# A change to a kernel

A Trainium2 kernel in raw Bass. Each change is traced through the code before it is run; then its result is given, and at the end why.

## The inputs

From the reference program:

~~~python
D_MODEL = 1024
BATCH = 1
SEQ = 512
DEPTH = 1
DEC_BATCH = 8
DEC_SEQ = 1
PAST_LEN = 4096
PAGE_SIZE = 128
D_CONV = D_MODEL
CONV_K = 31
GLA_HEADS = 4
GLA_DK = D_MODEL // 2
GLA_DV = D_MODEL
GLA_HK = GLA_DK // GLA_HEADS
GLA_HV = GLA_DV // GLA_HEADS
GLA_RANK = 16
GLA_TAU = 16.0
GLA_CHUNK = 64
D_FF = ((8 * D_MODEL // 3 + 255) // 256) * 256
N_ADA = 9
EPS = 1e-6
IN_SPLITS = (D_CONV, D_CONV, GLA_DK, GLA_DK, GLA_DV, GLA_DV, GLA_RANK, D_MODEL, D_MODEL)
N_IN = sum(IN_SPLITS)
kernel_name = 'hybrid_conformer_gla_decoder_step'
_drawn_inputs = setup_inputs
def setup_inputs(seed: int = 0) -> dict:
    key = jax.random.key(seed)
    ks = jax.random.split(key, 40)
    def nrm(k, shape, scale):
        return jax.random.normal(k, shape, dtype=jnp.float32) * scale
    def gain(k, shape):
        return 1.0 + nrm(k, shape, 0.02)
    L = DEPTH
    return {
        'x_prompt': nrm(ks[0], (BATCH, SEQ, D_MODEL), 1.0),
        'x_sample': nrm(ks[1], (DEC_BATCH, DEC_SEQ, D_MODEL), 1.0),
        'c_prompt': nrm(ks[2], (BATCH, D_MODEL), 1.0),
        'c_sample': nrm(ks[3], (DEC_BATCH, D_MODEL), 1.0),
        'state_conv': nrm(ks[4], (L, DEC_BATCH, CONV_K - 1, D_CONV), 0.5),
        'state_gla': nrm(ks[5], (L, DEC_BATCH, GLA_HEADS, GLA_HK, GLA_HV), 0.5),
        'w_ada': nrm(ks[6], (L, D_MODEL, N_ADA * D_MODEL), 0.5 * D_MODEL ** -0.5),
        'b_ada': nrm(ks[7], (L, N_ADA * D_MODEL), 0.01),
        'norm_ffn1': gain(ks[8], (L, D_MODEL)),
        'ffn1_gate': nrm(ks[9], (L, D_MODEL, D_FF), D_MODEL ** -0.5),
        'ffn1_up': nrm(ks[10], (L, D_MODEL, D_FF), D_MODEL ** -0.5),
        'ffn1_down': nrm(ks[11], (L, D_FF, D_MODEL), D_FF ** -0.5),
        'norm_mix': gain(ks[12], (L, D_MODEL)),
        'w_in': nrm(ks[13], (L, D_MODEL, N_IN), D_MODEL ** -0.5),
        'conv_w': nrm(ks[14], (L, CONV_K, D_CONV), CONV_K ** -0.5),
        'conv_b': nrm(ks[15], (L, D_CONV), 0.02),
        'conv_ln_g': gain(ks[16], (L, D_CONV)),
        'conv_ln_b': nrm(ks[17], (L, D_CONV), 0.02),
        'w_conv_out': nrm(ks[18], (L, D_CONV, D_MODEL), D_CONV ** -0.5),
        'w_alpha': nrm(ks[19], (L, GLA_RANK, GLA_DK), GLA_RANK ** -0.5),
        'b_alpha': nrm(ks[20], (L, GLA_DK), 0.1),
        'gla_norm': gain(ks[21], (L, GLA_DV)),
        'w_gla_out': nrm(ks[22], (L, GLA_DV, D_MODEL), GLA_DV ** -0.5),
        'w_out': nrm(ks[23], (L, D_MODEL, D_MODEL), D_MODEL ** -0.5),
        'norm_ffn2': gain(ks[24], (L, D_MODEL)),
        'ffn2_gate': nrm(ks[25], (L, D_MODEL, D_FF), D_MODEL ** -0.5),
        'ffn2_up': nrm(ks[26], (L, D_MODEL, D_FF), D_MODEL ** -0.5),
        'ffn2_down': nrm(ks[27], (L, D_FF, D_MODEL), D_FF ** -0.5),
        'norm_final': gain(ks[28], (D_MODEL,)),
        'w_ada_final': nrm(ks[29], (D_MODEL, 2 * D_MODEL), 0.5 * D_MODEL ** -0.5),
        'b_ada_final': nrm(ks[30], (2 * D_MODEL,), 0.01),
    }
def setup_inputs(seed=0):
    import zlib
    import numpy as np
    out = dict(_drawn_inputs(seed))
    spreads = {}
    factors = {'norm_ffn1': 8.0,
     'conv_b': 8.0,
     'conv_ln_g': 64.0,
     'conv_ln_b': 64.0,
     'gla_norm': 64.0,
     'norm_ffn2': 22.698,
     'norm_final': 7.582,
     'b_ada_final': 4.214}
    for name, (base, spread) in spreads.items():
        noise = np.random.default_rng([zlib.crc32(name.encode()), seed]).standard_normal(out[name].shape)
        drawn = base * np.exp(spread * noise) if base else spread * noise
        out[name] = __import__('jax').numpy.asarray(drawn.astype(out[name].dtype))
    for name, factor in factors.items():
        out[name] = (out[name] * factor).astype(out[name].dtype)
    return out
~~~

## The kernel

This version passes the check below. Parts that the changes do not touch are left out, as marked.

~~~python
from contextlib import ExitStack
import numpy as np
import concourse.bass as bass
from concourse import mybir
F32 = mybir.dt.float32
F32R = mybir.dt.float32r
BF16 = mybir.dt.bfloat16
U16 = mybir.dt.uint16
ALU = mybir.AluOpType
ACT = mybir.ActivationFunctionType
AX_X = mybir.AxisListType.X
P = 128
D = 1024
KT = D // P
NP = 512
NS = 8
N = NP + NS
HALF = N // 2
# ... lines 19 to 27 left out
EPS = 1e-6
# ... lines 29 to 32 left out
VECS = ["norm_ffn1", "norm_mix", "norm_ffn2", "norm_final", "conv_b", "conv_ln_g", "conv_ln_b",
        "gla_norm", "b_alpha"]
VROW = {name: 8 * j for j, name in enumerate(VECS)}
NVEC = 8 * 8 + 4
# ... lines 37 to 42 stand in the diff
NADA = 88
(SH1, SC1, GT1, SH2, SC2, GT2, SH3, SC3, GT3, SHF, SCF) = range(11)
class Lin:
    def __init__(self, base, per=0, i=None):
        self.base, self.per, self.i = base, per, i
    def __add__(self, k):
        return Lin(self.base + k, self.per, self.i)
    def half(self):
        return Lin(self.base // 2, self.per // 2, self.i)
    def value(self, mul=1, add=0):
        v = self.base * mul + add
        return v if self.i is None else self.i * (self.per * mul) + v
class Chain:
# ... lines 56 to 66 left out
    def wait(self, back=0):
        self.eng.wait_ge(self.sem, self.n.value(add=-back))
    def link(self, ins):
        self.mark(ins)
        self.wait()
# ... lines 72 to 77 left out
ADA_SLABS = NADA // 2
# ... lines 79 to 91 left out
def decoder_step(nc, a, o):
    at, UNITS = plan()
    A = {k: v for k, v in a.items()}
    with ExitStack() as ctx:
        def sb(name, shape, dt=F32):
            return ctx.enter_context(nc.sbuf_tensor(name, shape, dt))
# ... lines 98 to 105 left out
        def sem(name):
            return ctx.enter_context(nc.semaphore(name))
# ... lines 108 to 142 left out
        xtok, convs, vtok, ytok, o_lo = overlay(
            ("xtok", [P, 4, D], F32), ("convs", [P, 2 * D + KT * NS * TAPS], F32),
            ("vtok", [P, NC, D], F32), ("ytok", [P, 4, D], F32), ("o_lo", [P, KT, N], F32R))
        rows, wa1, o_hi, u = overlay(("rows", [P, 2 * D + 4 * P], F32), ("wa1", [P, 2, KT, 256], F32R),
# ... lines 147 to 152 left out
        sg = sb("sg", [P, 4, N])
        mod = sb("mod", [P, NADA, 10])
        vt = sb("vt", [P, NVEC + NADA])
# ... lines 156 to 168 left out
        vs, km = x_rows[:, 0:D], x_rows[:, D:2 * D].rearrange("p (b n) -> p b n", b=NS)
        x_rows_d = nc.dram_tensor("x_rows_d", [NS, 4 * N], F32, kind="Internal").ap()
        ysrow = d[0:NS, 0:2, :].rearrange("p a n -> p (a n)")[:, 0:D]
        crow = rows[0:9, 0:D]
        xsrow = rows[0:NS, D:2 * D]
        vrow = rows[0:NVEC, 2 * D:2 * D + P]
        brow = rows[0:NADA, 2 * D + P:2 * D + 2 * P]
        cwrow = rows[0:TAPS * 4, 2 * D + 2 * P:2 * D + 4 * P].rearrange("p (g n) -> p g n", g=2)
        srow = convs[0:120, 0:2 * D].rearrange("p (g n) -> p g n", g=2)
# ... lines 178 to 185 left out
        pu = [ctx.enter_context(nc.psum_tensor(f"pu{p}", [P, 2, 512], F32)) for p in range(2)]
        pg = ctx.enter_context(nc.psum_tensor("pg", [P, 4, 512], F32))
# ... lines 188 to 202 left out
        s_sq, s_sqf, s_ss = sem("square_ready"), sem("square_added"), sem("sums_in_psum")
        s_root, s_rstd, s_xn = sem("root_ready"), sem("rstd_ready"), sem("x_times_rstd")
# ... lines 205 to 241 left out
        def halves(v):
            return v.rearrange("p (e n) -> p e n", e=2)
        @block.sync
        def _(sp):
# ... lines 246 to 248 left out
            def load(n, slot, src, k=KT):
                if n.i is not None or n.base >= 4:
                    sp.wait_ge(s_lo, n.value(add=-2))
                    sp.sem_inc(s_free, 1)
                sp.dma_start(raw[:, slot, 0:k, :], src).then_inc(s_raw[slot], 16)
# ... lines 254 to 290 left out
        def _(pool):
            def ada_load(m, w, c):
                pool.wait_ge(s_wal, m.value(add=-5))
                pool.sem_inc(s_afree, 1)
# ... lines 295 to 314 left out
            nc.gpsimd.memset(eps[:], EPS).then_inc(s_const, 1)
# ... lines 316 to 346 left out
            for g in range(2):
                pool.dma_start(convs[0:120, g * D:(g + 1) * D], rows_st[g]).then_inc(s_ld["st"], 16)
# ... lines 349 to 356 left out
            pool.dma_start(o["conv_p"][0, 0], flat(sg[:])[0:TAPS - 1, 0:D]).then_inc(s_cst, 16)
            pool.dma_start(o["conv_s"][0, :, TAPS - 2, :], flat(sg[:])[TAPS - 1:TAPS - 1 + NS, 0:D]
# ... lines 359 to 382 left out
        def _(pe):
            mm = nc.tensor.matmul
            def weights_and_psum(n, p):
                pe.wait_ge(s_lo, n.value(add=1))
                if n.i is not None or n.base >= 2:
                    pe.wait_ge(s_evac[p], n.half().value())
            def unit(n, p, hi, lo, k_tiles=KT, ready=None, done=1):
                weights_and_psum(n, p)
                for k in range(k_tiles):
                    if ready is not None:
# ... lines 393 to 397 left out
                    for j, (w, m) in enumerate(((w_hi, hi), (w_hi, lo), (w_lo, hi))):
                        for e in range(2):
                            last = mm(pu[p][:, e, 0:HALF], w[p][:, k, :], m[:, k, e * HALF:(e + 1) * HALF],
                                      start=(k == 0 and j == 0), stop=(k == k_tiles - 1 and j == 2))
                last.then_inc(s_done, done)
            def unit_pair(n, hi, lo, s, v, between=None):
                for p in range(2):
                    weights_and_psum(n + p, p)
                for k in range(KT):
                    pe.wait_ge(s, v + k + 1)
                    if k == 1 and between is not None:
                        between()
                    for p in range(2):
                        for j, (w, m) in enumerate(((w_hi, hi), (w_hi, lo), (w_lo, hi))):
                            for e in range(2):
                                last = mm(pu[p][:, e, 0:HALF], w[p][:, k, :], m[:, k, e * HALF:(e + 1) * HALF],
# ... lines 414 to 425 left out
            def ada_transpose(m):
                slot = m.base % 2
                if m.i is not None or m.base >= 2:
                    pe.wait_ge(s_mod, m.value(add=-1))
                pe.wait_ge(s_ar, m.value(1, 1))
                for e in range(2):
# ... lines 432 to 445 stand in the diff
                rows_ps = pg[:, 2 + i % 2, 0:256]
                if i in SPLIT_AT:
# ... lines 448 to 454 left out
                else:
                    src, s_loaded, v = first_slot(i)
                    pe.wait_ge(s_te, 1)
                    pe.wait_ge(s_loaded, v)
                    for k in range(KT):
                        last = mm(rows_ps[0:10], c_f[:, k, :], src[:, k, :], start=(k == 0), stop=(k == KT - 1))
# ... lines 461 to 481 left out
            for t in range(KT):
                if t >= 4:
                    pe.wait_ge(s_td if t % 2 else s_te, (2 + t // 2 - 2) if t % 2 == 0 else t // 2 - 1)
                for c in range(4):
                    last = nc.tensor.transpose(pu[t % 4 // 2][:, t % 2, c * P:(c + 1) * P],
# ... lines 487 to 495 left out
            nc.tensor.transpose(pg[:, 1, 0:NVEC], vrow, ident[0:NVEC, 0:NVEC])
            nc.tensor.transpose(pg[:, 1, NVEC:NVEC + NADA], brow, ident[0:NADA, 0:NADA])
# ... lines 498 to 503 left out
            pe.wait_ge(s_td, 6)
            first_transpose(0)
# ... lines 506 to 513 stand in the diff
            def rest():
                first_transpose(ADA0 - 1)
                pe.wait_ge(s_const, CONSTS)
            def ffn(which):
# ... lines 518 to 520 left out
                for g in range(3):
                    n0 = at[f"up{which}_{g}"]
                    for i, k in bodies(pe, GROUPS[g] // 2, g == 0):
                        if g == 0 and i is None:
                            unit_pair(Lin(n0), h_hi, h_lo, s_h, (which - 1) * 3 * KT, rest if which == 1 else None)
                        for c in range(4):
                            if g or i is not None or c >= 2:
# ... lines 528 to 537 left out
            norm_sums(1)
            ada(Lin(ADA_SLABS - 2))
            ada(Lin(ADA_SLABS - 1))
            def state_transposes(t0):
                pe.wait_ge(s_ld["st"], 32)
                pe.wait_ge(s_rstd, 2)
# ... lines 544 to 547 left out
            def transpose_state(t):
                for g in range(2):
                    last = nc.tensor.transpose(pg[:, t % 4, g * 120:(g + 1) * 120],
                                               convs[0:120, g * D + t * P:g * D + (t + 1) * P], ident[0:120, 0:120])
                last.then_inc(s_cvt, 1)
            for i, k in bodies(pe, 4, 1):
                if i is None:
                    unit_pair(Lin(at["conv"]), h_hi, h_lo, s_h, KT)
                    pe.wait_ge(s_rstd, 2)
# ... lines 557 to 559 left out
                for c in range(4):
                    if i is not None or c >= 2:
                        unit(Lin(at["conv"] + 4 * k + c, 4, i), c % 2, h_hi, h_lo)
                    if i is None and c >= 2:
# ... lines 564 to 574 left out
            def logits(h):
# ... lines 576 to 582 left out
                for e in range(2):
                    last = mm(pg[:, b + e, 0:HALF], walpha[:, h * DK:(h + 1) * DK],
                              alr[:, e * HALF:(e + 1) * HALF], start=True, stop=True)
                last.then_inc(s_lg, 1)
            for i, k in bodies(pe, 2, 1):
                for c in range(4):
                    unit(Lin(at["qk"] + 4 * k + c, 4, i), c % 2, h_hi, h_lo)
                    if i is None and c == 0:
                        u_tails()
                    if i is None and c in (1, 2):
# ... lines 593 to 595 left out
            def v_transposes(i, k, e):
                for p in range(2):
                    pe.wait_ge(s_evac[p], Lin(at["v"] + 4 * k + 2 * e, 4, i).half().value(add=1))
                if i is not None or e:
# ... lines 600 to 612 left out
            def gram(h, l, rhs=None):
# ... lines 614 to 616 left out
                for c in range(NC):
                    m = M_[:, l % 2, c * CH:(c + 1) * CH]
                    last = mm(pg[:, l % 2, c * CH:(c + 1) * CH], m,
                              m if rhs is None else rhs[:, c * CH:(c + 1) * CH], start=True, stop=True)
# ... lines 621 to 690 left out
            sums(sg[:, 2, :]).then_inc(s_ss, 1)
            norm_sums(2)
            def o_sums(h):
                pe.wait_ge(s_osq, h + 1)
                pe.wait_ge(s_rstd, 3)
                if h >= 2:
                    pe.wait_ge(s_or, h - 1)
                for e in range(2):
                    for t in range(2):
                        last = mm(pg[:, 2 * (h % 2) + e, 0:HALF], ones[:],
                                  work_t[:, 2 * h + t, e * HALF:(e + 1) * HALF], start=(t == 0), stop=(t == 1))
                last.then_inc(s_os, 1)
            for i, k in bodies(pe, 2, 1):
                for c in range(4):
                    if i is None and c in (0, 2):
# ... lines 706 to 714 left out
            norm_sums(3)
            ffn(2)
            norm_sums(4)
            pe.wait_ge(s_ys, 1)
            for t in range(KT):
                last = nc.tensor.transpose(pu[0][0:NS, t // 4, (t % 4) * P:(t % 4 + 1) * P], x[:, t, NP:N], ident[:])
# ... lines 721 to 729 left out
        def _(act):
            af = nc.scalar.activation
            chain = Chain(act, s_ac)
# ... lines 733 to 740 left out
            def ada_split(m):
                act.wait_ge(s_ad, m.value(add=-1))
                src, s_loaded, v = ada_slot(m)
                act.wait_ge(s_loaded, v)
                nc.scalar.copy(wa[m.base % 2][:, 0], src).then_inc(s_wah, 1)
            def first_split(j):
# ... lines 747 to 751 left out
                src, s_loaded, v = first_slot(i)
                act.wait_ge(s_loaded, v)
                nc.scalar.copy(wa[j % 2][:, 0], src).then_inc(s_wah, 1)
# ... lines 755 to 761 left out
            def ada_rows(m):
                slot = m.base % 2
                if m.i is not None or m.base >= 2:
# ... lines 765 to 767 left out
            def psum(p):
                return pu[p][:, :, 0:HALF]
            def square(q, t, src, s=None, v=0):
                if t.i is not None or t.base >= 2:
                    act.wait_ge(s_sqf, t.value(add=KT * q - 1))
# ... lines 773 to 782 stand in the diff
                    full = sg[:, t % 2, 0:NP]
                    af(full, full, ACT.Identity, bias=mod[:, 8 * sh + t, 0:1], scale=mod[:, 8 * sc + t, 0:1]
                       ).then_inc(s_hf, 1)
# ... lines 786 to 793 left out
            for name in VECS:
                v = A[name] if name == "norm_final" else A[name][0]
                r = v.shape[0] // P
                act.dma_start(vrow[VROW[name]:VROW[name] + r, :], v.rearrange("(r n) -> r n", n=P)
# ... lines 798 to 803 left out
            act.wait_ge(s_cf, 1)
            act.wait_ge(s_tp, 1)
            af(c_f[:, :, 0:9], pg[:, 0, 0:80].rearrange("p (t n) -> p t n", n=10)[:, :, 0:9], ACT.Silu
# ... lines 807 to 812 stand in the diff
            first_split(0)
            first_rows(0)
            act.wait_ge(s_te, 5)
            act.wait_ge(s_td, 5)
            for t in range(0, 4):
                square(0, Lin(t), x)
            first_rows(1)
            for t in range(4, KT):
# ... lines 821 to 827 stand in the diff
            first_split(3)
            first_rows(5)
            modulate(0, SC1, SH1, range(0, 2))
# ... lines 831 to 838 left out
            def ffn(which):
# ... lines 840 to 843 left out
                for g in range(3):
                    n0 = at[f"up{which}_{g}"]
                    a0 = (which - 1) * (FF // P) + sum(GROUPS[:g])
                    for i, k0 in bodies(act, GROUPS[g] // 2, n0 == 0):
                        for c in range(4):
# ... lines 849 to 851 left out
                            if c < 2:
                                act.wait_ge(s_a, hidden(HIDDEN0))
                                af(halves(sg[:, c, :]), psum(c), ACT.Silu).then_inc(s_evac[c], 1)
                            else:
                                act.wait_ge(s_evac[c % 2], n.half().value(1, 1))
                                nc.scalar.copy(tile(f_hi, Lin(2 * k0 + c - 2, 2, i).value()), sg[:, c - 2, :]
                                               ).then_inc(s_ahi, 1)
# ... lines 859 to 864 stand in the diff
                            square((1, 4)[which - 1], Lin(c), x, s_x, (2, 6)[which - 1] * KT)
                    else:
                        with act.Fori(0, 2) as i:
                            for c in range(4):
# ... lines 869 to 875 stand in the diff
            def conv_units(i, n0, per):
                for c in range(4):
                    n = Lin(n0 + c, per, i)
                    step(n)
                    if c < 2:
                        if i is not None:
                            act.wait_ge(s_evac[c], n.half().value())
                        af(halves(sg[:, c, :]), psum(c), ACT.Sigmoid).then_inc(s_evac[c], 1)
                    elif i is None:
# ... lines 885 to 894 left out
            for e in (1, 0):
                nc.scalar.copy(alr[:, e * HALF:(e + 1) * HALF], pu[0][0:RANK, e, 0:HALF]).then_inc(s_evac[e], 2)
            for c in range(2):
                act.wait_ge(s_raw[1], Lin(n).half().half().value(16, 16))
                act.sem_inc(s_hi, 1)
# ... lines 900 to 902 left out
            def z_out(h):
                act.wait_ge(s_lg, h + 1)
                b = 2 * (h % 2)
                af(halves(lb[:, h, :]), pg[:, b:b + 2, 0:HALF], ACT.Identity,
                   bias=vt[:, VROW["b_alpha"] + h:VROW["b_alpha"] + h + 1]).then_inc(s_z, 1)
            def log1p(heads):
                for h in heads:
                    act.wait_ge(s_az, h + 1)
                    w = sg[:, 2 + h % 2, :]
                    chain.mark(af(w, w, ACT.Exp, scale=-1.0))
                chain.wait()
# ... lines 914 to 916 left out
            for i, k in bodies(act, 2, 1):
                for c in range(4):
                    step(Lin(at["qk"] + 4 * k + c, 4, i))
                    af(halves(tile(qk, Lin(2 * c + k, 1, i).value())), psum(c % 2), ACT.Copy,
                       scale=DK ** -0.5 if i is None else 1.0).then_inc(s_evac[c % 2], 1)
                    if i is None:
                        if c == 0:
                            act.wait_ge(s_ct, 1)
                            nc.scalar.copy(flat(sg[:])[0:38, 0:D].rearrange("p (e n) -> p e n", e=2), pg[0:38, 0:2, :]
# ... lines 926 to 935 left out
            with act.Fori(0, 2) as i:
                for c in range(4):
                    step(Lin(at["v"] + c, 4, i))
                    nc.scalar.copy(halves(sg[:, c, :]), psum(c % 2)).then_inc(s_evac[c % 2], 1)
# ... lines 940 to 946 left out
            def gate(i, c):
# ... lines 948 to 952 left out
                t = af(halves(sg[:, j, :]), psum(p), ACT.Tanh, scale=0.5)
                t.then_inc(s_gt if c < 4 else s_evac[p], 1)
                act.wait_ge(s_evac[p], n.half().value(1, 1))
                act.dma_start(gates_d[c // 4][bass.ds(i * 4 + j, 1)].rearrange("o p n -> (o p) n"), sg[:, j, :]
                              ).then_inc(s_gsp[j], 16)
# ... lines 958 to 963 stand in the diff
                    for s in range(6):
                        gate(i, 6 * hh + s)
# ... lines 966 to 988 left out
                            act.wait_ge(s_o, h.value(2, 2))
                            nc.scalar.copy(dst[:, :, 0:NP], pg[:, 2:4, :]).then_inc(s_oe, 1)
# ... lines 991 to 1007 stand in the diff
                    act.wait_ge(s_os, j + 1)
                    af(halves(lb[:, j, :]), pg[:, b:b + 2, 0:HALF], ACT.Ln, scale=1 / DV, bias=eps[:]).then_inc(s_ol, 1)
# ... lines 1010 to 1012 left out
            for i, k in bodies(act, 2, 1):
                if i is None:
# ... lines 1015 to 1017 left out
                for c in range(4):
                    t = Lin(4 * k + c, 4, i)
                    if i is not None:
# ... lines 1021 to 1028 left out
                    act.wait_ge(s_mf, i * 4 + (c + 1))
                    nc.scalar.copy(tile(h_hi, i * 4 + c), sg[:, c % 2, :]).then_inc(s_mh, 1)
            for i, k in bodies(act, 2, 1):
# ... lines 1032 to 1041 stand in the diff
                   scale=mod[:, 8 * SCF + t, 0:1]).then_inc(s_yn, 1)
            act.wait_ge(s_yt, 1)
            nc.scalar.copy(ysrow.rearrange("p (e n) -> p e n", e=2), pu[0][0:NS, :, :]).then_inc(s_yse, 1)
        @block.vector
        def _(dve):
            V = nc.vector
            chain = Chain(dve, s_dv)
# ... lines 1049 to 1059 left out
            def psum(p):
                return pu[p][:, :, 0:HALF]
            def part(j):
                return mod[:, 8 * j:8 * j + 8, :]
            def vec(r):
                return vt[:, r:r + KT].unsqueeze(2).to_broadcast([P, KT, 10])
# ... lines 1066 to 1074 left out
            def first_out(i):
                m = FIRST[i]
                dve.wait_ge(s_at, i + 1)
                bias = vt[:, NVEC + 2 * m:NVEC + 2 * m + 2].unsqueeze(2).to_broadcast([P, 2, 10])
                V.tensor_tensor(mod[:, 2 * m:2 * m + 2, :], pg[:, i % 2, 0:20].rearrange("p (t c) -> p t c", t=2),
                                bias, ALU.add).then_inc(s_mod, 1)
                if i % 2:
                    dve.wait_ge(s_mod, i + 1)
                    sc = mod[:, 8 * SC1 + i - 1:8 * SC1 + i + 1, :]
                    gain = vt[:, VROW["norm_ffn1"] + i - 1:VROW["norm_ffn1"] + i + 1].unsqueeze(2).to_broadcast([P, 2, 10])
                    chain.link(V.scalar_tensor_tensor(sc, sc, 1.0, gain, ALU.add, ALU.mult))
            def ada_out(m):
                dve.wait_ge(s_at, m.value(1, 1))
                bias = vt[:, bass.ds(m.value(2, NVEC), 2)].unsqueeze(2).to_broadcast([P, 2, 10])
# ... lines 1089 to 1091 left out
            def scale_of(j, gain):
                dve.wait_ge(s_mod, 4 * j + 4)
                chain.link(V.scalar_tensor_tensor(part(j), part(j), 1.0, vec(VROW[gain]), ALU.add, ALU.mult))
            def gate_of(j):
                dve.wait_ge(s_mod, 4 * j + 4)
                chain.link(V.tensor_scalar(part(j), part(j), 0.5, None, ALU.mult))
            def add_square(q, t):
                dve.wait_ge(s_sq, t.value(add=KT * q + 1))
                if t.i is None and t.base == 0:
                    V.tensor_copy(sg[:, 2, :], sg[:, 0, :]).then_inc(s_sqf, 1)
# ... lines 1102 to 1107 stand in the diff
                chain.link(V.scalar_tensor_tensor(halves(w), ps, n * EPS, halves(w), ALU.add, ALU.mult))
                chain.link(V.tensor_scalar(w, w, -0.5 / n, 1.5, ALU.mult, ALU.add))
# ... lines 1110 to 1116 stand in the diff
                        dve.wait_ge(s_h, k - 1)
                    V.tensor_tensor(sg[:, k % 2, 0:NP], x[:, k, 0:NP], sg[:, 3, 0:NP], ALU.mult).then_inc(s_xn, 1)
                two = slice(t, t + 2)
                rs = sg[:, 3, NP:N].unsqueeze(1).to_broadcast([P, 2, NS])
                chain.link(V.tensor_tensor(hs[:, two, :], x[:, two, NP:N], rs, ALU.mult))
                chain.link(V.tensor_tensor(hs[:, two, :], hs[:, two, :], part(SC1)[:, two, 1:9], ALU.mult))
                chain.link(V.tensor_tensor(hs[:, two, :], hs[:, two, :], part(SH1)[:, two, 1:9], ALU.add))
                chain.link(V.tensor_copy(h_hi[:, two, NP:N], hs[:, two, :]))
# ... lines 1125 to 1129 left out
            def modulate(j, sc, sh, final=False):
                rstd(j + 1)
                dve.wait_ge(s_rstd, j + 1)
                def samples():
                    rs = sg[:, 3, NP:N].unsqueeze(1).to_broadcast([P, KT, NS])
                    chain.link(V.tensor_tensor(hs[:], x[:, :, NP:N], rs, ALU.mult))
                    chain.link(V.tensor_tensor(hs[:], hs[:], part(sc)[:, :, 1:9], ALU.mult))
                    if final:
                        V.tensor_tensor(x[:, :, NP:N], hs[:], part(sh)[:, :, 1:9], ALU.add).then_inc(s_ys, 1)
                    else:
                        chain.link(V.tensor_tensor(hs[:], hs[:], part(sh)[:, :, 1:9], ALU.add))
                        chain.link(V.tensor_copy(h_hi[:, :, NP:N], hs[:]))
                        V.tensor_tensor(h_lo[:, :, NP:N], hs[:], h_hi[:, :, NP:N].bitcast(F32), ALU.subtract)
                def normed(t):
# ... lines 1144 to 1147 left out
                    V.tensor_tensor(sg[:, t % 2, 0:NP], x[:, t, 0:NP], sg[:, 3, 0:NP], ALU.mult).then_inc(s_xn, 1)
# ... lines 1149 to 1164 left out
            def residual(n, m, gt):
                p = n.base % 2
                g = lambda a, b: flat(mod[:, bass.ds(m + 8 * gt, 1), a:b])
                ps = pu[p]
                V.scalar_tensor_tensor(tile(x, m, 0, HALF), ps[:, 0, 0:HALF], g(0, 1), tile(x, m, 0, HALF),
                                       ALU.mult, ALU.add)
                V.scalar_tensor_tensor(tile(x, m, HALF, NP), ps[:, 1, 0:NP - HALF], g(0, 1), tile(x, m, HALF, NP),
                                       ALU.mult, ALU.add)
                V.tensor_tensor(t8[:, p, :], ps[:, 1, NP - HALF:HALF], g(1, 9), ALU.mult).then_inc(s_evac[p], 1)
# ... lines 1174 to 1179 left out
            for t in range(1, KT, 2):
                dve.wait_ge(s_tp, 2 + t)
                V.tensor_copy(x[:, t, 0:NP], pu[t % 4 // 2][:, 1, :]).then_inc(s_td, 1)
# ... lines 1183 to 1196 stand in the diff
            dve.wait_ge(s_rstd, 1)
            first_out(2)
            first_split(2)
# ... lines 1200 to 1213 left out
            def ffn(which, gt):
# ... lines 1215 to 1220 left out
                for g in range(3):
                    n0 = at[f"up{which}_{g}"]
                    a1 = a0 + sum(GROUPS[:g])
                    for i, k0 in bodies(dve, GROUPS[g] // 2, n0 == 0):
                        for c in range(4):
                            n = Lin(n0 + 4 * k0 + c, 4, i)
                            step(n)
                            if c >= 2:
# ... lines 1229 to 1231 left out
                                V.tensor_tensor(halves(s), halves(s), psum(p), ALU.mult).then_inc(s_evac[p], 1)
# ... lines 1233 to 1240 left out
                    if g == 2:
                        q = (1, 4)[which - 1]
                        for c in range(8):
                            step(Lin(n0 + c), n0 + c + 2 < UNITS)
                            residual(Lin(n0 + c), c, gt)
# ... lines 1246 to 1252 stand in the diff
                                n = Lin(n0 + c, 4, i)
                                step(n)
                                residual(n, i * 4 + c, gt)
# ... lines 1256 to 1262 left out
            chain.link(V.memset(u[:, :, 0:TAPS - 1], 0.0))
            V.memset(SC, 0.0)
            def conv_first(pair):
                for t in (2 * pair, 2 * pair + 1):
                    conv.mark(V.tensor_scalar(d[:, t, 0:NP], u[:, t, 0:NP], cw[:, t:t + 1],
                                              vt[:, VROW["conv_b"] + t:VROW["conv_b"] + t + 1], ALU.mult, ALU.add))
            def conv_taps(pair, tap, count):
                for s in range(count):
                    for t in (2 * pair, 2 * pair + 1):
                        conv.wait(back=1)
                        conv.mark(V.scalar_tensor_tensor(
                            d[:, t, 0:NP], flat(u[:, t:t + 1, bass.ds(tap + s, NP)]),
                            cw[:, bass.ds((tap + s) * KT + t, 1)], d[:, t, 0:NP], ALU.mult, ALU.add))
            def conv_units(i, n0, per, t0, taps=False):
                for c in range(4):
                    n = Lin(n0 + c, per, i)
                    step(n)
                    if c >= 2:
                        p = c % 2
                        dve.wait_ge(s_evac[p], (n + (-2)).half().value(1, 1))
                        V.tensor_tensor(halves(tile(u, t0 + p, TAPS - 1, UP)), halves(sg[:, p, :]), psum(p),
                                        ALU.mult).then_inc(s_evac[p], 1)
# ... lines 1285 to 1295 left out
            for c in range(2):
                dve.wait_ge(s_raw[1], Lin(n).half().half().value(16, 16))
                dve.wait_ge(s_hi, n + 3 + c)
                dve.sem_inc(s_lo, 1)
            for c in range(2, 4):
                step(Lin(n + c))
            def sample_conv():
# ... lines 1303 to 1305 left out
                chain.link(V.tensor_copy(sT[:, :, :, TAPS - 1], u[:, :, UP - NS:UP]))
                taps = cw[:].rearrange("p (j t) -> p t j", t=KT)
                for t in range(KT):
                    chain.mark(V.tensor_tensor(sT[:, t], sT[:, t], taps[:, t:t + 1, :].to_broadcast([P, NS, TAPS]),
                                               ALU.mult))
                chain.wait()
                for t in range(KT):
                    chain.mark(V.tensor_reduce(d[:, t, NP:N], sT[:, t], AX_X, ALU.add))
                chain.wait()
                V.tensor_tensor(d[:, :, NP:N], d[:, :, NP:N],
                                vt[:, VROW["conv_b"]:VROW["conv_b"] + KT].unsqueeze(2).to_broadcast([P, KT, NS]),
                                ALU.add).then_inc(s_cvs, 1)
            def abs_z(h):
                dve.wait_ge(s_z, h + 1)
                z = lb[:, h, :]
                V.scalar_tensor_tensor(sg[:, 2 + h % 2, :], z, -1.0, z, ALU.mult, ALU.max).then_inc(s_az, 1)
            def decay(h):
                z = lb[:, h, :]
                dve.wait_ge(s_l, h + 1)
                chain.link(V.scalar_tensor_tensor(z, z, 0.0, sg[:, 2 + h % 2, :], ALU.min, ALU.subtract))
                for c in range(NC):
                    v = lb[:, h, c * CH:(c + 1) * CH]
                    last = V.tensor_tensor_scan(v, ones[:], v, 0.0, ALU.mult, ALU.add)
# ... lines 1329 to 1366 left out
            def mix(h, l):
# ... lines 1368 to 1374 left out
                V.tensor_tensor(m[:, :, 1, :], e[:, :, 1, :], q[:, :, 1, :], ALU.mult)
                V.tensor_tensor(m[:, :, 0, :], e[:, :, 0, :], k[:, :, 0, :], ALU.mult).then_inc(s_gm, 1)
            def merge(h, l):
                if l:
                    dve.wait_ge(s_gp, h.value(8, l))
                    dve.sem_inc(s_merge, 1)
# ... lines 1381 to 1383 left out
            def sample_states(h, r):
                dve.wait_ge(s_ko, h.value(2, r + 1))
                for b in range(4):
                    j = 4 * r + b
                    V.scalar_tensor_tensor(ST[:, j, :], ST[:, j, :], EB[:, NP + j:NP + j + 1],
                                           pg[:, 2 + b // 2, (b % 2) * DV:(b % 2 + 1) * DV],
                                           ALU.mult, ALU.add).then_inc(s_sn, 1)
            with dve.Fori(0, 2) as i:
                conv.loop(i, 46)
                chain.loop(i, 5)
                for hh in range(2):
                    h = Lin(hh, 2, i)
                    for s in range(6):
# ... lines 1397 to 1399 left out
                        if c < 4:
                            dve.wait_ge(s_gt, i * 4 + (c + 1))
                            V.scalar_tensor_tensor(halves(sg[:, c, :]), halves(sg[:, c, :]), 1.0, psum(c % 2),
                                                   ALU.add, ALU.mult).then_inc(s_evac[c % 2], 1)
                        if s == 0:
# ... lines 1405 to 1410 left out
                            V.tensor_tensor(M_[:, 0, 0:NP], E_[:, 0, :], tile(qk, h.value(2, 1), 0, NP),
                                            ALU.mult).then_inc(s_gm, 1)
                            diff(h, 0)
                            diff(h, 1)
                        if s == 1:
                            dve.wait_ge(s_kt, h.value(1, 1))
                            V.tensor_tensor(QS, EB[:, 0:NP], tile(qk, h.value(2), 0, NP), ALU.mult).then_inc(s_gm, 1)
# ... lines 1418 to 1422 left out
                            V.tensor_tensor(km, ks8[:].unsqueeze(1).to_broadcast([NS, NS, DK]),
                                            ident[0:NS, 0:NS].unsqueeze(2).to_broadcast([NS, NS, DK]),
                                            ALU.mult).then_inc(s_km, 1)
                        if s == 2:
# ... lines 1427 to 1429 left out
                            for k in range(1, NC):
                                dve.wait_ge(s_S, h.value(4, k))
                                V.scalar_tensor_tensor(SB[:, k, :], SB[:, k - 1, :], EB[:, k * CH + CH - 1:(k + 1) * CH],
                                                       pg[:, 2 + k // 2, (k % 2) * DV:(k % 2 + 1) * DV],
                                                       ALU.mult, ALU.add).then_inc(s_S, 1)
# ... lines 1435 to 1447 left out
                        if s == 4:
# ... lines 1449 to 1452 left out
                            V.tensor_scalar(M_[:, 1, 0:NP], tile(qk, h.value(2, 1), 0, NP), 1.0, None, ALU.mult
                                            ).then_inc(s_gm, 1)
                            merge(h, 5)
                        if s == 5:
                            dve.wait_ge(s_gg, h.value(8, 8))
                            dve.sem_inc(s_merge, 1)
# ... lines 1459 to 1463 left out
                        if c == 11:
                            for t in range(5):
                                chain.link(V.tensor_tensor(lb[:, 0, :], (d if t == 0 else lb)[:, 0, :],
                                                           d[:, t + 1, :], ALU.add))
            conv.end(2)
            chain.end(2)
# ... lines 1470 to 1475 left out
            dve.wait_ge(s_ss, 3)
            chain.link(V.tensor_scalar(halves(sg[:, 3, :]), pg[:, 0:2, 0:HALF], 1 / D, None, ALU.mult))
            def centered(t):
                V.tensor_tensor(d[:, t, :], d[:, t, :], sg[:, 3, :], ALU.subtract).then_inc(s_cen, 1)
            def scaled(t):
                V.tensor_tensor(d[:, t, :], d[:, t, :], sg[:, 3, :], ALU.mult).then_inc(s_xn, 1)
            centered(0)
            centered(1)
# ... lines 1484 to 1490 stand in the diff
            scaled(1)
            for t in range(KT):
# ... lines 1493 to 1496 left out
            def o_rstd(h):
# ... lines 1498 to 1500 left out
                refine(lb[:, h, :], pg[:, 2 * (h % 2):2 * (h % 2) + 2, 0:HALF], DV).then_inc(s_or, 1)
            def yconv_unit(t):
                step(t + at["yconv"])
                m = halves(tile(work_t, t.value(add=KT)))
                V.scalar_tensor_tensor(m, m, 1.0, psum(t.base % 2), ALU.add, ALU.mult).then_inc(s_evac[t.base % 2], 1)
            o_rstd(0)
            o_rstd(1)
            gn = vt[:, VROW["gla_norm"]:VROW["gla_norm"] + KT]
            chain.link(V.tensor_scalar(gn, gn, 0.5, None, ALU.mult))
            dve.wait_ge(s_gr["gc"], 16)
            for i, k in bodies(dve, 2, 1):
                if i is None:
# ... lines 1513 to 1518 left out
                for c in range(4):
                    t = Lin(4 * k + c, 4, i)
                    if i is not None:
# ... lines 1522 to 1525 left out
                    V.tensor_tensor(ot, ot, tile(lb, Lin(2 * k + c // 2, 2, i).value()), ALU.mult).then_inc(s_ox, 1)
                    dve.wait_ge(s_ox, t.value(add=1))
                    V.scalar_tensor_tensor(ot, ot, vt[:, bass.ds(t.value(add=VROW["gla_norm"]), 1)],
                                           tile(d, t.value()), ALU.mult, ALU.mult).then_inc(s_of, 1)
# ... lines 1530 to 1533 left out
            with dve.Fori(0, 2) as i:
                for c in range(4):
# ... lines 1536 to 1539 left out
                    V.scalar_tensor_tensor(halves(s), halves(tile(work_t, t)), 1.0, psum(c % 2),
                                           ALU.add, ALU.mult).then_inc(s_evac[c % 2], 1)
# ... lines 1542 to 1546 left out
            for i, k in bodies(dve, 2, 1):
                for c in range(4):
                    n = Lin(at["out"] + 4 * k + c, 4, i)
                    step(n)
# ... lines 1551 to 1557 stand in the diff
            scale_of(SCF, "norm_final")
            modulate(4, SCF, SHF, final=True)
_INS = ["x_prompt", "x_sample", "c_prompt", "c_sample", "state_conv", "state_gla", "w_ada", "b_ada", "norm_ffn1",
        "ffn1_gate", "ffn1_up", "ffn1_down", "norm_mix", "w_in", "conv_w", "conv_b", "conv_ln_g", "conv_ln_b",
        "w_conv_out", "w_alpha", "b_alpha", "gla_norm", "w_gla_out", "w_out", "norm_ffn2", "ffn2_gate", "ffn2_up",
        "ffn2_down", "norm_final", "w_ada_final", "b_ada_final"]
_OUTS = {"y_prompt": (1, NP, D), "y_sample": (NS, 1, D), "conv_p": (1, 1, TAPS - 1, D),
         "gla_p": (1, 1, HEADS, DK, DV), "conv_s": (1, NS, TAPS - 1, D), "gla_s": (1, NS, HEADS, DK, DV)}
# ... lines 1566 to 1575 left out
~~~

## The check

Each version is built for the chip and then run in the instruction-level simulator with its race detector on. The run must end, and the outputs must be finite and agree with the reference within bounds. A version can fail by a data race, a semaphore race, a deadlock, NaN or inf, wrong values, a read of memory that it has not written, or a refusal by the build. The simulator fills memory that was never written with NaN and refuses most reads of bytes that still belong to an earlier tile. The race detector takes semaphore waits and drains, with what follows from them, as order. Queue order serves between TensorE's matmuls and transposes, except in the row-tile case below; on another engine it does not order a compute instruction's write after an earlier compute instruction's read, whatever the distance. It also counts as data races, when nothing orders them, two engines on one PSUM bank and 32-partition quadrant, reads included; two matmuls from different row tiles of one tiling mode into one bank and quadrant; and two Pool instructions in which different Q7 cores both read or both write the same 16 partitions, the cores being counted from each operand's start partition. A wait on an engine's compute instruction covers its earlier compute instructions. Most reads of SBUF or PSUM bytes last written under another tensor's name are refused, padding included.

## Change 1, to the kernel above

~~~diff
--- before.py
+++ after.py
@@ -37,6 +37,7 @@
 TAPS_AT = [1, 2, 1, 1, 2, 0, 1, 2, 1, 2, 2, 0]
 TAPS2_AT = [0, 0, 1, 1, 1, 2, 0, 0, 1, 1, 1, 0]
 HIDDEN0 = 2
+LN_EXP, SILU, SIGMOID, EXP_TANH = "natural_log_exp_and_others", "silu_and_others", "sigmoid_and_others", "exp_and_others"
 CONSTS = 30
 CONSTS_START = 3
 CONSTS_SMALL = 7
@@ -432,14 +433,16 @@
                     last = mm(pg[:, slot, 10 * e:10 * e + 10], rows_a[:, slot, e * P:(e + 1) * P], sel[:],
                               start=True, stop=True)
                 last.then_inc(s_at, 1)
-            def sums(src, ps=pg):
+            def sums(src, ps=pg, start=True, stop=True):
                 for e in range(2):
                     last = mm(ps[:, e, 0:HALF], ones[:], src[:, e * HALF:(e + 1) * HALF],
-                              start=True, stop=True)
+                              start=start, stop=stop)
                 return last
-            def norm_sums(q):
-                pe.wait_ge(s_sqf, KT * (q + 1))
-                sums(sg[:, 2, :]).then_inc(s_ss, 1)
+            def norm_sums(q, ps=pg):
+                pe.wait_ge(s_sqf, KT * (q + 1) - 1)
+                sums(sg[:, 2, :], ps, stop=False)
+                pe.wait_ge(s_sq, KT * (q + 1))
+                sums(sg[:, 1, :], ps, start=False).then_inc(s_ss, 1)
             def first_ada(i):
                 if i >= 2:
                     pe.wait_ge(s_ar, i - 1)
@@ -506,8 +509,7 @@
             first_ada(2)
             first_transpose(1)
             pe.wait_ge(s_te, 5)
-            pe.wait_ge(s_sqf, KT)
-            sums(sg[:, 2, :], pu[1]).then_inc(s_ss, 1)
+            norm_sums(0, pu[1])
             for i in range(3, ADA0):
                 first_ada(i)
                 first_transpose(i - 1)
@@ -773,10 +775,12 @@
                 if s is not None:
                     act.wait_ge(s, t.value(add=v + 1))
                 af(sg[:, t.base % 2, :], tile(src, t.value()), ACT.Square).then_inc(s_sq, 1)
-            def rstd(ss, ps=pg):
+            def rstd(ss, then, ps=pg):
                 act.wait_ge(s_ss, ss)
                 chain.link(af(halves(sg[:, 3, :]), ps[:, 0:2, 0:HALF], ACT.Ln, scale=1 / D, bias=eps[:]))
                 af(sg[:, 3, :], sg[:, 3, :], ACT.Exp, scale=-0.5).then_inc(s_root, 1)
+                if then is not None:
+                    act.preload_act_table_set(then)
             def modulate(j, sc, sh, tiles=range(KT)):
                 for t in tiles:
                     act.wait_ge(s_xn, KT * j + t + 1)
@@ -807,6 +811,7 @@
                ).then_inc(s_te, 1)
             act.wait_ge(s_te, 1)
             nc.scalar.copy(c_hl[:, :, 0:10], c_f[:]).then_inc(s_c, 1)
+            act.preload_act_table_set(LN_EXP)
             for t in range(0, KT, 2):
                 act.wait_ge(s_tp, 2 + t)
                 nc.scalar.copy(x[:, t, 0:NP], pu[t % 4 // 2][:, 0, :]).then_inc(s_te, 1)
@@ -821,7 +826,7 @@
                 square(0, Lin(t), x)
             first_split(1)
             first_rows(2)
-            rstd(1, pu[1])
+            rstd(1, SILU, pu[1])
             first_rows(3)
             first_split(2)
             first_rows(4)
@@ -859,6 +864,7 @@
                             ada_part(c, ADA_UP[g] + 2 * k0, i)
                     n0 = at[f"down{which}_{g}"]
                     if g == 2:
+                        act.preload_act_table_set(LN_EXP)
                         for c in range(8):
                             step(Lin(n0 + c), n0 + c + 2 < UNITS)
                             ada_part(c, ADA_DOWN[g], None)
@@ -869,7 +875,7 @@
                                 step(Lin(n0 + c, 4, i))
                                 ada_part(c, ADA_DOWN[g], i)
             ffn(1)
-            rstd(2)
+            rstd(2, SIGMOID)
             ada_rows(Lin(ADA_SLABS - 2))
             ada_rows(Lin(ADA_SLABS - 1))
             modulate(1, SC2, SH2)
@@ -958,6 +964,7 @@
             def exp(h, l):
                 act.wait_ge(s_gd, h.value(8, l + 2))
                 af(E_[:, l % 2, :], E_[:, l % 2, :], ACT.Exp, scale=1 / 16).then_inc(s_ge, 1)
+            act.preload_act_table_set(EXP_TANH)
             with act.Fori(0, 2) as i:
                 for hh in range(2):
                     h = Lin(hh, 2, i)
@@ -991,17 +998,19 @@
                 for j in range(4):
                     act.wait_ge(s_gsp[j], i * 48 + 48)
             act.wait_ge(s_oe, 2 * HEADS)
+            act.preload_act_table_set(LN_EXP)
             for h in range(HEADS):
                 af(work_t[:, 2 * h:2 * h + 2, :], qk[:, 2 * h:2 * h + 2, :], ACT.Square).then_inc(s_osq, 1)
             for t in range(KT):
                 square(2, Lin(t), d, s_cen)
-            rstd(4)
+            rstd(4, SILU)
             for t in range(KT):
                 act.wait_ge(s_xn, 2 * KT + t + 1)
                 af(d[:, t, :], d[:, t, :], ACT.Silu, scale=vt[:, VROW["conv_ln_g"] + t:VROW["conv_ln_g"] + t + 1],
                    bias=vt[:, VROW["conv_ln_b"] + t:VROW["conv_ln_b"] + t + 1]).then_inc(s_hf, 1)
                 act.wait_ge(s_hf, 2 * KT + t + 1)
                 nc.scalar.copy(h_hi[:, t, :], d[:, t, :]).then_inc(s_hh, 1)
+            act.preload_act_table_set(LN_EXP)
             def o_roots(h):
                 for j in (h, h + 1):
                     b = 2 * (j % 2)
@@ -1032,10 +1041,10 @@
                 for c in range(4):
                     step(Lin(at["out"] + 4 * k + c, 4, i))
                     square(3, Lin(4 * k + c, 4, i), x, s_x, 3 * KT)
-            rstd(5)
+            rstd(5, SILU)
             modulate(3, SC3, SH3)
             ffn(2)
-            rstd(6)
+            rstd(6, None)
             for t in range(KT):
                 act.wait_ge(s_xn, 4 * KT + t + 1)
                 af(x[:, t, 0:NP], sg[:, t % 2, 0:NP], ACT.Identity, bias=mod[:, 8 * SHF + t, 0:1],
@@ -1102,6 +1111,13 @@
                 else:
                     dve.wait_ge(s_sqf, t.value(add=KT * q))
                     V.tensor_tensor(sg[:, 2, :], sg[:, 2, :], sg[:, t.base % 2, :], ALU.add).then_inc(s_sqf, 1)
+            def last_square():
+                dve.sem_inc(s_sqf, 1)
+            def refine_d(r, ps):
+                w = sg[:, 2, :]
+                chain.link(V.scalar_tensor_tensor(halves(w), ps, D * EPS, halves(r), ALU.add, ALU.mult))
+                chain.link(V.tensor_tensor(w, w, r, ALU.mult))
+                return V.scalar_tensor_tensor(r, w, -3.0 * D, r, ALU.add, ALU.mult)
             def refine(r, ps, n):
                 w = sg[:, 2, :]
                 chain.link(V.tensor_tensor(w, r, r, ALU.mult))
@@ -1110,7 +1126,7 @@
                 return V.tensor_tensor(r, r, w, ALU.mult)
             def rstd(j, ps=pg):
                 dve.wait_ge(s_root, j)
-                refine(sg[:, 3, :], ps[:, 0:2, 0:HALF], D).then_inc(s_rstd, 1)
+                refine_d(sg[:, 3, :], ps[:, 0:2, 0:HALF]).then_inc(s_rstd, 1)
             def first_tiles(t):
                 for k in (t, t + 1):
                     if k >= 2:
@@ -1183,14 +1199,19 @@
             dve.wait_ge(s_tp, 2 + KT)
             V.tensor_copy(x[:, :, NP:N], pg[:, 0, 0:KT * NS].rearrange("p (t n) -> p t n", n=NS)).then_inc(s_td, 1)
             dve.wait_ge(s_tp, 3 + KT)
-            V.tensor_copy(vt[:], pg[:, 1, 0:NVEC + NADA])
+            chain.link(V.tensor_copy(vt[:], pg[:, 1, 0:NVEC + NADA]))
             V.tensor_copy(cw[:], pg[:, 1, 160:160 + TAPS * KT]).then_inc(s_td, 1)
+            gains = vt[:, 0:VROW["norm_final"] + KT]
+            chain.link(V.tensor_scalar(gains, gains, -0.5 / D, None, ALU.mult))
+            gains = vt[:, VROW["conv_ln_g"]:VROW["conv_ln_g"] + KT]
+            chain.link(V.tensor_scalar(gains, gains, -0.5 / D, None, ALU.mult))
             first_split(0)
             for t in range(4):
                 add_square(0, Lin(t))
             first_out(0)
-            for t in range(4, KT):
+            for t in range(4, KT - 1):
                 add_square(0, Lin(t))
+            last_square()
             first_out(1)
             first_split(1)
             rstd(1, pu[1])
@@ -1246,7 +1267,7 @@
                             if c:
                                 add_square(q, Lin(c - 1))
                             ada_part(c, ADA_DOWN[g], None)
-                        add_square(q, Lin(KT - 1))
+                        last_square()
                     else:
                         with dve.Fori(0, 2) as i:
                             for c in range(4):
@@ -1484,7 +1505,9 @@
             for t in range(KT):
                 if t + 2 < KT:
                     centered(t + 2)
-                add_square(2, Lin(t))
+                if t + 1 < KT:
+                    add_square(2, Lin(t))
+            last_square()
             rstd(3)
             dve.wait_ge(s_rstd, 3)
             scaled(0)
@@ -1551,7 +1574,7 @@
                     residual(n, Lin(4 * k + c, 4, i).value(), GT2)
                     if i is not None or c:
                         add_square(3, Lin(4 * k + c - 1, 4, i))
-            add_square(3, Lin(KT - 1))
+            last_square()
             scale_of(SC3, "norm_ffn2")
             modulate(3, SC3, SH3)
             ffn(2, GT3)
~~~

### Trace

1. Hunks, in order.
- Names for activation table sets.
- PE: `sums` gets start/stop flags. `norm_sums` becomes two accumulating passes over sg[:,2] and sg[:,1] into banks 0,1 of pg (or of pu[1]), waiting on s_sqf at 8(q+1)-1 and s_sq at 8(q+1). The q=0 call uses it.
- ACT: `rstd` takes a table set; several preloads are added.
- DVE: `last_square` (a bare `dve.sem_inc(s_sqf, 1)`) and `refine_d` are added, and `rstd` uses the latter.
- DVE setup: the vt copy is linked, and two gain ranges are scaled by -0.5/D.
- DVE norms 0 to 4: the eighth `add_square` is replaced by `last_square`.

2. Is the new refinement right? The old form gives r(1.5 - 0.5·r²(ps+n·EPS)/n). The new one sets w = (ps + D·EPS)·r, then w·r, then (w - 3D)·r. That is -2D times the old value. The gains carry -0.5/D, and the product is 1. One operand is PSUM and the rest SBUF, which VectorE allows. Each of the first two operations is linked before the next reads w.

3. Do the scaled gains cover every use? VROW puts norm_ffn1, norm_mix, norm_ffn2 and norm_final at 0, 8, 16, 24, so `vt[:, 0:32]` holds exactly those. conv_b at 32 stays, conv_ln_g at 40:48 is scaled, and conv_ln_b at 48 stays. gla_norm at 56 still meets plain `refine(..., DV)`. Shifts are added after the product and need no factor. Samples multiply by the same sg[:,3] and part(sc). The values agree.

4. Does another engine read a gain before its rewrite? s_td reaches its count at the cw copy, ahead of the scaling. ACT reads conv_ln_g only after `act.wait_ge(s_xn, 2 * KT + t + 1)`, which comes from DVE instructions far later. `first_out` reads norm_ffn1 on DVE after both links. The `V.tensor_copy(vt...)` is now linked too, so the scaling reads landed data.

5. Is the matmul group right? For e=0 and e=1 the outputs are in different banks. In each bank the first pass has start=True, stop=False, and the second start=False, stop=True. No other matmul stands between them in `norm_sums`. Tile 7 lies in slot 7%2 = 1, so sg[:,1] is the missing square. ACT writes it after s_sqf ≥ 8q+6, when tile 5 has left slot 1. Total: tiles 0 to 6 in sg[:,2], plus tile 7.

6. Can sg[:,1] or sg[:,2] be overwritten before PE reads? `refine_d` writes sg[:,2] after s_root, which follows s_ss. sg[:,1] is rewritten by normed products after rstd. Given correct thresholds, both are ordered.

7. Thresholds of s_sqf, q=0. `add_square(0, 0)` makes it 1. For t=1 DVE waits for 1 and makes it 2. For t=6 DVE waits for s_sqf ≥ 6, issues `V.tensor_tensor(sg[:, 2, :], ..., ALU.add).then_inc(s_sqf, 1)`, and this increment comes only at completion. The very next DVE action is `last_square()`, just `dve.sem_inc(s_sqf, 1)`. No wait for 7 stands between them.
Is the second increment held until the first lands? The Trainium skill's PSUM page separates engine instructions from sequencer ones: a semaphore operation on the sequencer waits only for earlier instructions to be dispatched, not completed. So with the t=6 addition in flight the semaphore can go 6 to 7 by the bare increment.

8. Who waits for 7? PE does: `pe.wait_ge(s_sqf, KT * (q + 1) - 1)`, then `sums(sg[:, 2, :], ps, stop=False)`. Two increments can meet this wait: the addition's, or the bare one. In the second case PE streams sg[:,2] while DVE writes it. The following `pe.wait_ge(s_sq, 8)` waits on ACT's square, not on the addition, and comes after the first pass. In the old code the eighth addition waited for s_sqf ≥ 7 before its own increment, so the count was unambiguous.

9. Other norms. q=2: `add_square(2, 6)` at t=6 is followed at t=7 by no `centered` and no add, then `last_square()`; the same fault. q=3: the loop ends with the tile 6 addition, then `last_square()`; the same. For q=1 and q=4, `ada_part(7, ...)` stands between; its body is left out.

10. Does the earlier PE threshold expose pg? For q=1, s_sqf 15 is posted by `add_square(q, Lin(6))` before `ada_part(7)`. If that part holds an `ada_out` reading pg[:, slot], `norm_sums(1)` may write that bank meanwhile. The deciding lines are left out; a PSUM conflict is possible there, but later than q=0.

11. Do existing bare increments argue otherwise? `dve.sem_inc(s_merge, 1)`, `pool.sem_inc(s_afree, 1)` and `sp.sem_inc(s_free, 1)` each follow a wait on a different semaphore. `dve.sem_inc(s_lo, 1)` and `act.sem_inc(s_hi, 1)` may share theirs with engine instructions, but the lines before them are left out, so nothing is settled by them.

12. Table preloads. LN_EXP precedes the Ln and Exp uses, SILU the ffn, SIGMOID conv, EXP_TANH the gate loop. Square and Identity are cheap functions that the skill's ScalarE page describes as filler in every set. No data buffer changes.

13. Weighing. The arithmetic, slots and accumulation hold. The first fault met is at norm 0: the bare increment of s_sqf is unordered with the in-flight addition's increment, and PE's wait for 7 can be met by either. Its consequence is a possible early read of sg[:,2], and the possible pg conflict ranks behind. The forecast is a semaphore race, with doubt only about whether the checker places `sem_inc` behind earlier DVE completions.

Verdict before the run: it fails with a semaphore race (chance of passing: 30 in 100).

### Result

The version failed with a semaphore race.

~~~text
SemaphoreRace: PE (I-912) waits for semaphore $136 square_added >= 7, which can be met by DVE (I-9804) (incremented it to 3), DVE (I-9807) (incremented it to 4), DVE (I-9812) (incremented it to 5), DVE (I-9815) (incremented it to 6), DVE (I-9818) (incremented it to 7) and also by DVE (I-9804) (incremented it to 3), DVE (I-9807) (incremented it to 4), DVE (I-9812) (incremented it to 5), DVE (I-9815) (incremented it to 6), DVE (I-9819) (incremented it to 8): on hardware the wait may pass after either.
~~~

## Trying a fix

Steps 7 and 8 found it: PE I-912 waits for `square_added` >= 7, met through DVE I-9818 or bare increment I-9819. The repair posts the eighth count from an ordered engine instruction and makes PE count it, which also restores the cover for step 10's pg reads.

~~~diff
--- before.py
+++ after.py
@@ -440,5 +440,5 @@
                 return last
             def norm_sums(q, ps=pg):
-                pe.wait_ge(s_sqf, KT * (q + 1) - 1)
+                pe.wait_ge(s_sqf, KT * (q + 1))
                 sums(sg[:, 2, :], ps, stop=False)
                 pe.wait_ge(s_sq, KT * (q + 1))
@@ -1112,6 +1112,7 @@
                     dve.wait_ge(s_sqf, t.value(add=KT * q))
                     V.tensor_tensor(sg[:, 2, :], sg[:, 2, :], sg[:, t.base % 2, :], ALU.add).then_inc(s_sqf, 1)
-            def last_square():
-                dve.sem_inc(s_sqf, 1)
+            def last_square(q):
+                dve.wait_ge(s_sqf, KT * (q + 1) - 1)
+                V.tensor_copy(sg[:, 2, 0:1], sg[:, 2, 0:1]).then_inc(s_sqf, 1)
             def refine_d(r, ps):
                 w = sg[:, 2, :]
@@ -1212,5 +1213,5 @@
             for t in range(4, KT - 1):
                 add_square(0, Lin(t))
-            last_square()
+            last_square(0)
             first_out(1)
             first_split(1)
@@ -1268,5 +1269,5 @@
                                 add_square(q, Lin(c - 1))
                             ada_part(c, ADA_DOWN[g], None)
-                        last_square()
+                        last_square(q)
                     else:
                         with dve.Fori(0, 2) as i:
@@ -1508,5 +1509,5 @@
                 if t + 1 < KT:
                     add_square(2, Lin(t))
-            last_square()
+            last_square(2)
             rstd(3)
             dve.wait_ge(s_rstd, 3)
@@ -1575,5 +1576,5 @@
                     if i is not None or c:
                         add_square(3, Lin(4 * k + c - 1, 4, i))
-            last_square()
+            last_square(3)
             scale_of(SC3, "norm_ffn2")
             modulate(3, SC3, SH3)
~~~

Each norm still posts eight increments, now all from DVE instructions in order. PE counts all eight, so the tile 6 addition, the one-column copy and earlier DVE reads of pg precede its sums. The copy waits for seven, leaves its values unchanged, and drops no order that the old eighth addition gave. The remaining risk is a second fault in the preloads or in the two-pass sum, which the trace judged sound; it weighs less than the restored order. Chance of passing: 85 in 100.

The patched version passed the check.

The pass confirms that the semaphore race is gone; the patched version was not run on a chip. The patch cures the fault with more order than needed: by the rule below, a wait for `KT * (q + 1) - 1` before the bare increment would remove this race. PE gives up starting its first pass at that count. "drops no order" is false, since DVE's eighth `s_sq` wait stays gone. The cover for step 10's pg reads is a guess at left-out lines.

## Why change 1 failed

The Trainium skill's PSUM page states the rule: an engine-attached update fires on completion, while a sequencer-only one follows dispatch alone. An increment left out of a wait's count is safe if ordered after the wait, or after the increments that the wait counted. Before the change PE counted all eight, and the eighth addition's own wait on `s_sqf` put it after the seventh. A chip would be exposed too: by the page, the early increment can admit stale or half-written sums. Harm on a chip: not run.

The trace in hindsight. The forecast was right. Steps 7 and 8 decided it. Step 9 rightly finds the same pattern at norms 2 and 3; the message reports only norm 0.

Step 11 is false in "the lines before them are left out": directly before `act.sem_inc(s_hi, 1)` and `dve.sem_inc(s_lo, 1)` waits on `s_raw[1]` and `s_hi` are printed. Step 12 is false in "LN_EXP precedes the Ln and Exp uses": `exp(h, l)` runs after the `EXP_TANH` preload. It also calls Square "filler in every set", but the page's list reads relu, copy, identity, abs.

Step 10 rested on left-out lines. The patched version raises that PE threshold from 15 to 16 and posts the sixteenth count from a DVE instruction after `ada_part(7)`, so its pass does not settle whether 15 would have exposed pg.

To carry over. For each wait for at least a count, check that every increment it does not count is ordered after the wait or after the increments that it counts. A bare `sem_inc` does not get the second order from its place in the queue behind an engine instruction; a wait on that instruction's count gives it.
